# A change to a kernel

A Trainium2 kernel in raw Bass. Each change is traced through the code before it is run; then its result is given, and at the end why.

## The inputs

From the reference program:

~~~python
D_MODEL = 2048
BATCH = 1
SEQ = 256
DEPTH = 2
CHUNK = 64
HEAD_DIM = 64
N_Q_HEADS = 16
N_KV_HEADS = 2
GQA_GROUP = N_Q_HEADS // N_KV_HEADS
ATTN_WIDTH = N_Q_HEADS * HEAD_DIM
KV_WIDTH = N_KV_HEADS * HEAD_DIM
WINDOW = 128
WINDOW_CHUNKS = WINDOW // CHUNK
CONV_CH = D_MODEL - ATTN_WIDTH
CONV_WIDTH = 31
SHORT_CONV_WIDTH = 3
SHORT_CONV_CH = D_MODEL
EVEN_IN = 2 * CONV_CH + ATTN_WIDTH + 2 * KV_WIDTH
ODD_IN = 3 * SHORT_CONV_CH
D_FF = -(-8 * D_MODEL // (3 * 256)) * 256
N_EVEN = (DEPTH + 1) // 2
N_ODD = DEPTH // 2
RMS_EPS = 1e-6
LN_EPS = 1e-5
MASK_VALUE = -1e30
kernel_name = 'hybrid_conformer_swa_shortconv_encoder'
_drawn_inputs = setup_inputs
def setup_inputs(seed: int = 0) -> dict:
    key = jax.random.key(seed)
    ks = jax.random.split(key, 20)
    f32 = jnp.float32
    res_scale = (2.0 * DEPTH) ** -0.5
    def nrm(k, shape, s):
        return jax.random.normal(k, shape, f32) * s
    return {
        'x': jax.random.normal(ks[0], (BATCH, SEQ, D_MODEL), f32),
        'mix_norm_g': 1.0 + nrm(ks[1], (DEPTH, D_MODEL), 0.02),
        'ffn_norm_g': 1.0 + nrm(ks[2], (DEPTH, D_MODEL), 0.02),
        'hy_w_in': nrm(ks[3], (N_EVEN, D_MODEL, EVEN_IN), D_MODEL ** -0.5),
        'hy_w_out': nrm(ks[4], (N_EVEN, D_MODEL, D_MODEL), D_MODEL ** -0.5 * res_scale),
        'conv_dw_w': nrm(ks[5], (N_EVEN, CONV_WIDTH, CONV_CH), CONV_WIDTH ** -0.5),
        'conv_dw_b': nrm(ks[6], (N_EVEN, CONV_CH), 0.02),
        'conv_ln_g': 1.0 + nrm(ks[7], (N_EVEN, CONV_CH), 0.02),
        'conv_ln_b': nrm(ks[8], (N_EVEN, CONV_CH), 0.02),
        'q_norm_g': 1.0 + nrm(ks[9], (N_EVEN, HEAD_DIM), 0.02),
        'k_norm_g': 1.0 + nrm(ks[10], (N_EVEN, HEAD_DIM), 0.02),
        'attn_sinks': nrm(ks[11], (N_EVEN, N_Q_HEADS), 1.0),
        'sc_w_in': nrm(ks[12], (N_ODD, D_MODEL, ODD_IN), D_MODEL ** -0.5),
        'sc_conv_w': nrm(ks[13], (N_ODD, SHORT_CONV_WIDTH, SHORT_CONV_CH), SHORT_CONV_WIDTH ** -0.5),
        'sc_w_out': nrm(ks[14], (N_ODD, SHORT_CONV_CH, D_MODEL), SHORT_CONV_CH ** -0.5 * res_scale),
        'ffn_w_gate': nrm(ks[15], (DEPTH, D_MODEL, D_FF), D_MODEL ** -0.5),
        'ffn_w_up': nrm(ks[16], (DEPTH, D_MODEL, D_FF), D_MODEL ** -0.5),
        'ffn_w_down': nrm(ks[17], (DEPTH, D_FF, D_MODEL), D_FF ** -0.5 * res_scale),
    }
def setup_inputs(seed=0):
    import zlib
    import numpy as np
    out = dict(_drawn_inputs(seed))
    spreads = {}
    factors = {'mix_norm_g': 3.378,
     'ffn_norm_g': 4.727,
     'conv_dw_b': 4.867,
     'conv_ln_g': 8.0,
     'conv_ln_b': 8.0,
     'q_norm_g': 8.0,
     'k_norm_g': 8.0,
     'attn_sinks': 3.106}
    for name, (base, spread) in spreads.items():
        noise = np.random.default_rng([zlib.crc32(name.encode()), seed]).standard_normal(out[name].shape)
        drawn = base * np.exp(spread * noise) if base else spread * noise
        out[name] = __import__('jax').numpy.asarray(drawn.astype(out[name].dtype))
    for name, factor in factors.items():
        out[name] = (out[name] * factor).astype(out[name].dtype)
    return out
~~~

## The kernel

This version passes the check below. Parts that the changes do not touch are left out, as marked.

~~~python
from contextlib import ExitStack
import concourse.bass as bass
from concourse import mybir
F32 = mybir.dt.float32
F32R = mybir.dt.float32r
ALU = mybir.AluOpType
ACT = mybir.ActivationFunctionType
AX_X = mybir.AxisListType.X
P = 128
NB = 512
RING = 4
SLOT_K = 2
RMS_EPS = 1e-6
LN_EPS = 1e-5
def ds(start, size):
    return bass.ds(start, size)
class Plan:
    def __init__(self):
        self.slots = 0
        self.pair_uses = [0, 0, 0]
        self.jobs = {}
        self.groups = {}
        self.bank_uses = [0, 0]
        self.highs = {}
        self.lows = {}
    def job(self, name, pair, k_tiles):
        self.jobs[name] = (self.slots, pair, self.pair_uses[pair])
        self.slots += k_tiles // SLOT_K
        self.pair_uses[pair] += 1
    def group(self, name, high=False, low=False):
        n = len(self.groups)
        self.groups[name] = (n, n % 2, self.bank_uses[n % 2])
        self.bank_uses[n % 2] += 1
        if high:
            self.split(name, low)
    def split(self, name, low=True):
        self.highs[name] = len(self.highs)
        if low:
            self.lows[name] = len(self.lows)
def encoder_kernel(nc, x_in, w_in, w_out, sc_in, sc_out, w_gate, w_up, w_down, cols_in, tables_in, out):
    SEQ, D = x_in.shape
    FF = w_gate.shape[2]
    DEPTH = w_gate.shape[0]
    TT = SEQ // P
    KD = D // P
    KF = FF // P
    NJ = D // NB
    NF = FF // NB
    BK = NB // P
    CHUNK, HD, HQ, HKV = 64, 64, 16, 2
    GQ = HQ // HKV
    AW = HQ * HD
    CC = D - AW
    KC = CC // P
    TAPS = 31
    PAD = TAPS - 1
    KVW = HKV * HD
    assert TT == 2 and DEPTH == 2 and KVW == P and CC == 2 * NB and AW == 2 * NB
    SD = KD // SLOT_K
    SF = KF // SLOT_K
    SH = SD // 2
    MIXG, FFNG = 0, DEPTH * KD
    DWW = FFNG + DEPTH * KD
    DWB = DWW + KC * TAPS
    LNG = DWB + KC
    LNB = LNG + KC
    SCW = LNB + KC
    QG = SCW + 3 * KD
    KG = QG + HD
    SINK = KG + HD
    NCOLS = SINK + HQ
    plan = Plan()
    for b in range(NJ):
        for t in range(TT):
            plan.group(("x", 0, b, t), high=True, low=True)
    plan.job("g0", 1, KD)
    plan.job("a0", 0, KD)
    plan.job("kv", 1, KD)
# ... lines 79 to 88 left out
    P_GROUPS = (2, 4, 2, 4)
    P_BEFORE = (0, 2, 6, 8)
# ... lines 91 to 112 left out
    def plan_ffn(layer, norm_after):
        for i in range(NF):
            plan.job(("gate", layer, i), 0, KD)
            plan.job(("up", layer, i), 1, KD)
            for t in range(TT):
                plan.group(("y", layer, i, t), high=True)
        for nb in range(NJ):
            plan.job(("down", layer, nb), nb % 2, KF)
        if norm_after is not None:
            for b in range(NJ):
                for t in range(TT):
                    plan.group(("x", norm_after, b, t), high=True, low=True)
# ... lines 125 to 139 left out
    JOB, GROUP, HIGH, LOW, SLOTS = plan.jobs, plan.groups, plan.highs, plan.lows, plan.slots
    assert SLOTS % RING == 0
    assert all(JOB[("gate", la, 0)][0] % RING == 0 for la in range(DEPTH)) and JOB[("cg", 0)][0] % RING == 0
    with ExitStack() as ctx:
        def sb(name, shape, dt=F32, stack=ctx):
            return stack.enter_context(nc.sbuf_tensor(name, shape, dt))
        def sem(name):
            return ctx.enter_context(nc.semaphore(name))
        xs = sb("xs", [P, TT, D])
        xT_hi = sb("xT_hi", [P, KD, SEQ], F32R)
        xT_lo = sb("xT_lo", [P, KD, SEQ], F32R)
        w_raw = sb("w_raw", [P, RING, SLOT_K, NB])
        w_hi = sb("w_hi", [P, RING, SLOT_K, NB], F32R)
        w_lo = sb("w_lo", [P, RING, SLOT_K, NB], F32R)
        cols = sb("cols", [P, NCOLS])
        tables = sb("tables", [P, P + P + SEQ])
# ... lines 156 to 167 left out
        with ExitStack() as early:
# ... lines 169 to 183 left out
            k_gain = sb("k_gain", [P, HD], F32, early)
            qk_ms = [sb(f"qk_ms{n}", [P, TT, HKV if n == 0 else GQ], F32, early) for n in range(3)]
            qk_r = [sb(f"qk_r{n}", [P, TT, HKV if n == 0 else GQ], F32, early) for n in range(3)]
            qk_t = [sb(f"qk_t{n}", [P, TT, HKV if n == 0 else GQ], F32, early) for n in range(3)]
            top = sb("top", [P, TT, GQ], F32, early)
            neg_top = sb("neg_top", [P, TT, GQ], F32, early)
# ... lines 190 to 206 left out
        EARLY_TAPS = len(dve_taps)
        dve_taps += [(c, k) for k in range(TAPS) for c in (6, 7)]
        FIRST_TAP, SECOND_TAPS = JOB["kv"][0] + 7, JOB["q1"][0] + 7
        def products_by(s):
            if s < SECOND_TAPS:
                return max(0, min(s - FIRST_TAP + 1, TAPS))
            return TAPS + min(4 * (s - SECOND_TAPS + 1), 2 * TAPS)
        def pool_adds(n):
            return n - n // TAPS
        acc_place = {1: 0, 2: 1, 3: 0, 6: 0, 7: 1}
        pairs = [[ctx.enter_context(nc.psum_tensor(f"pair{p}_{t}", [P, NB], F32)) for t in range(TT)]
                 for p in range(3)]
        tbank = [ctx.enter_context(nc.psum_tensor(f"tbank{b}", [P, NB], F32)) for b in range(2)]
# ... lines 220 to 256 left out
        silu_done = sem("silu_done")
        c3_done = sem("c3_done")
        dve_step = sem("dve_step")
        act_step = sem("act_step")
        stored = sem("stored")
        def col(c, n=1):
            return cols[:, c:c + n]
        def tok(t):
            return slice(t * P, (t + 1) * P)
        def blk(b):
            return slice(b * NB, (b + 1) * NB)
        def bank4(b):
            return tbank[b][:, :].rearrange("p (k n) -> p k n", n=P)
        block = ctx.enter_context(nc.Block())
        @block.sync
        def _(sp):
            def place_free(s, per=0, rep=0):
                if s >= RING:
                    sp.wait_ge(w_lo_odd if s % 2 else w_lo_even, (s - RING) // 2 + 1 + (per // 2) * rep)
            def load_slot(s, source, cols_n=NB):
                r = s % RING
                sp.dma_start(w_raw[:, r, :, 0:cols_n], source).then_inc(w_loaded[r], 16)
            def load_job(s0, w, k0, slots, start, per=0, rep=0, cols_n=NB, swap=False):
                view = w.rearrange("(k p) n -> p k n", p=P)[:, :, ds(start, cols_n)]
                for q in ([1, 0] if swap else [0, 1]) + list(range(2, slots)):
                    k = k0 + SLOT_K * q
                    if swap and q == 1:
                        place_free(s0, per, rep)
                    if not (swap and q == 0):
                        place_free(s0 + q, per, rep)
                    load_slot(s0 + q, view[:, k:k + SLOT_K, :], cols_n)
            first = w_in.rearrange("(k p) n -> p k n", p=P)
            for b in range(NJ):
                sp.dma_start(xs[:, :, blk(b)],
                             x_in.rearrange("(t p) n -> p t n", p=P)[:, :, blk(b)]).then_inc(x_loaded[b], 16)
                if b:
                    load_slot(b - 1, first[:, SLOT_K * (b - 1):SLOT_K * b, ds(CC, NB)])
            starts = {"g0": CC, "a0": 0, "kv": 2 * CC + AW, "q0": 2 * CC, "g1": CC + NB, "a1": NB,
                      "q1": 2 * CC + NB}
            for name, start in starts.items():
                s0, done = JOB[name][0], NJ - 1 if name == "g0" else 0
                load_job(s0 + done, w_in, SLOT_K * done, SD - done, start, cols_n=2 * KVW if name == "kv" else NB)
            for g in range(HKV):
                for nb in range(NJ):
                    load_job(JOB[("attn_out", g, nb)][0], w_out, KC + KC // 2 * g, SH // 2, nb * NB)
            for nb in range(NJ):
                load_job(JOB[("conv_out", nb)][0], w_out, 0, SH, nb * NB)
            def ffn(layer):
                s0 = JOB[("gate", layer, 0)][0]
                with sp.Fori(1, NF + 1) as n:
                    i = n - 1
                    load_job(s0, w_gate[layer], 0, SD, i * NB, 2 * SD, i)
                    load_job(s0 + SD, w_up[layer], 0, SD, i * NB, 2 * SD, i)
                for nb in range(NJ):
                    load_job(JOB[("down", layer, nb)][0], w_down[layer], 0, SF, nb * NB)
            ffn(0)
            s0 = JOB[("cg", 0)][0]
            with sp.Fori(1, NJ + 1) as n:
                j = n - 1
                load_job(s0, sc_in, 0, SD, j * NB + D, 3 * SD, j)
                load_job(s0 + SD, sc_in, 0, SD, j * NB + 2 * D, 3 * SD, j)
                load_job(s0 + 2 * SD, sc_in, 0, SD, j * NB, 3 * SD, j, swap=True)
            for nb in range(NJ):
                load_job(JOB[("sc_out", nb)][0], sc_out, 0, SD, nb * NB)
            ffn(1)
            for nb in range(NJ):
                _, pair, uses = JOB[("down", 1, nb)]
                sp.wait_ge(pair_read[pair], uses + 1)
                sp.dma_start(out.rearrange("(t p) n -> p t n", p=P)[:, :, blk(nb)],
                             xs[:, :, blk(nb)]).then_inc(stored, 16)
            sp.wait_ge(stored, 16 * NJ)
        @block.gpsimd
        def _(pool):
            nc.gpsimd.memset(ones[:, :], 1.0 / CC).then_inc(ones_ready, 1)
            def low(s, place):
                pool.wait_ge(w_hi_ready, s + 1)
                nc.gpsimd.tensor_tensor(w_lo[:, place, :, :], w_raw[:, place, :, :],
                                        w_hi[:, place, :, :].bitcast(F32), ALU.subtract).then_inc(w_lo_odd, 1)
            def add_taps(a, b):
                for n in range(a, min(b, len(pool_taps))):
                    c, k = pool_taps[n]
                    if k == 0:
                        continue
                    pool.wait_ge(product_ready, n + 1)
                    if k > 1:
                        pool.wait_ge(pool_tap_done, pool_adds(n - 1))
                    nc.gpsimd.tensor_tensor(cv[:, c, :], products[:, n % 4, :], cv[:, c, :],
                                            ALU.add).then_inc(pool_tap_done, 1)
# ... lines 345 to 352 left out
        def _(pe):
            def slots(job, q0, q1, hi, lo, k0=0, per=0, rep=0, pair_per=0, n=NB, last=None):
                s0, pair, uses = JOB[job]
                last = q1 if last is None else last
                if q0 == 0 and (uses or pair_per):
                    pe.wait_ge(pair_read[pair], uses + pair_per * rep)
                for q in range(q0, q1):
                    s = s0 + q
                    r = s % RING
                    pe.wait_ge(w_lo_odd if s % 2 else w_lo_even, s // 2 + 1 + (per // 2) * rep)
                    for kk in range(SLOT_K):
                        k = k0 + SLOT_K * q + kk
                        first, end = (q == 0 and kk == 0), (q == last - 1 and kk == SLOT_K - 1)
                        for t in range(TT):
                            o = pairs[pair][t][:, 0:n]
                            nc.tensor.matmul(o, hi[:, k, tok(t)], w_hi[:, r, kk, 0:n], start=first, stop=False)
                            nc.tensor.matmul(o, hi[:, k, tok(t)], w_lo[:, r, kk, 0:n], start=False, stop=False)
                            mm = nc.tensor.matmul(o, lo[:, k, tok(t)], w_hi[:, r, kk, 0:n], start=False, stop=end)
                    mm.then_inc(w_used, 1)
            def bank_free(group, per=0, rep=0):
                _, b, uses = GROUP[group]
                if uses:
                    pe.wait_ge(t_read[b], uses + per * rep)
                return b
            def transposes(group, sources, per=0, rep=0):
                b = bank_free(group, per, rep)
                for n, source in enumerate(sources):
                    mm = nc.tensor.transpose(tbank[b][:, n * P:(n + 1) * P], source, ident)
                mm.then_inc(t_ready, 1)
            def x_transposes(norm, b):
                for t in range(TT):
                    transposes(("x", norm, b, t),
                               [xs[:, t, b * NB + k * P:b * NB + (k + 1) * P] for k in range(BK)])
            def x_split(norm, b):
                pe.wait_ge(lo_ready, LOW[("x", norm, b, TT - 1)] + 1)
            def read_out(job, per=0, rep=0):
                _, pair, uses = JOB[job]
                pe.wait_ge(pair_read[pair], uses + 1 + per * rep)
            def block_transposes(name, source, per=0, rep=0):
                for t in range(TT):
                    transposes(name + (t,), [source[:, t, k * P:(k + 1) * P] for k in range(BK)], per, rep)
            pe.wait_ge(tables_loaded, 16)
            def x_arrived(b):
                pe.wait_ge(x_loaded[b], 16)
                x_transposes(0, b)
            x_arrived(0)
            x_arrived(1)
            def keys_of(t):
                return P if t == 0 else SEQ
            def query_transposes(g):
                pe.wait_ge(qk_normed, 2 + g)
                for t in range(TT):
                    transposes(("qT", g, t), [q_tok[:, t, (4 * g + j) * P:(4 * g + j + 1) * P] for j in range(4)])
            def score_products(hh):
                g, t = hh // 2, hh % 2
                _, b, uses = GROUP[("qT", g, t)]
                pe.wait_ge(t_read[b], uses + 1)
                for r in range(4):
                    b = bank_free(("sc", hh, r))
                    e = r % 2
                    for m in range(2):
                        mm = nc.tensor.matmul(tbank[b][:, m * SEQ:m * SEQ + keys_of(t)],
                                              qT[e * HD:(e + 1) * HD, 4 * g + 2 * (r // 2) + m, tok(t)],
                                              kT[e * HD:(e + 1) * HD, g, 0:keys_of(t)], start=True, stop=True)
                    mm.then_inc(t_ready, 1)
            def prob_transposes(hh, r):
                kb = 1 + hh % 2
                per = 4 // kb
                transposes(("p", hh, r), [scores[hh % 2][:, per * r + m, c * P:(c + 1) * P]
                                          for m in range(per) for c in range(kb)])
# ... lines 423 to 437 left out
            def attend(hh):
                pe.wait_ge(p_ready, hh + 1)
                prob_transposes(hh, 0)
                for r in range(P_GROUPS[hh]):
                    if r + 1 < P_GROUPS[hh]:
                        prob_transposes(hh, r + 1)
                    if r == 0 and hh:
                        pe.wait_ge(o_ready, hh)
                    value_products(hh, r)
            def heads_transposes(g):
                for t in range(TT):
                    pe.wait_ge(o_ready, 2 * g + t + 1)
                    transposes(("o", g, t), [mixed[:, t, k * P:(k + 1) * P] for k in range(4)])
            for b in range(NJ):
                x_split(0, b)
                slots("g0", 2 * b, 2 * b + 2, xT_hi, xT_lo, last=SD)
                if b + 2 < NJ:
                    x_arrived(b + 2)
# ... lines 456 to 482 left out
            def attn_out(g, nb, q0, q1):
                slots(("attn_out", g, nb), q0, q1, mT_hi, mT_lo, k0=KC + KC // 2 * g, last=2)
            def heads_split(g):
                for t in range(TT):
                    _, b, uses = GROUP[("o", g, t)]
                    pe.wait_ge(t_read[b], uses + 1)
# ... lines 489 to 505 left out
            for c in range(KC):
                if (c, TAPS - 1) in dve_taps:
                    pe.wait_ge(tap_done, dve_taps.index((c, TAPS - 1)) + 1)
                else:
                    pe.wait_ge(pool_tap_done, pool_adds(pool_taps.index((c, TAPS - 1))))
                mm = nc.tensor.matmul(tbank[b][:, 0:SEQ], ones[:, :], cv[:, c, :], start=(c == 0), stop=(c == KC - 1))
# ... lines 512 to 518 left out
            for nb in range(NJ):
                job = ("conv_out", nb)
                if nb == 0:
                    for q in range(SH):
                        pe.wait_ge(lo_ready, LOW[("ln", q)] + 1)
                        slots(job, q, q + 1, mT_hi, mT_lo, last=SH)
                else:
                    slots(job, 0, 2, mT_hi, mT_lo, last=SH)
                    read_out(("conv_out", nb - 1))
                    x_transposes(1, nb - 1)
                    slots(job, 2, SH, mT_hi, mT_lo)
            def first_block(job, norm, last_out, last=SD):
                for b in range(2):
                    x_split(norm, b)
                    slots(job, 2 * b, 2 * b + 2, xT_hi, xT_lo, last=last)
                read_out(last_out)
                x_transposes(norm, NJ - 1)
                x_split(norm, 2)
                slots(job, 4, 6, xT_hi, xT_lo, last=last)
                x_split(norm, 3)
                slots(job, 6, SD, xT_hi, xT_lo)
            def ffn(layer, norm, last_out, norm_after):
# ... lines 541 to 582 left out
            for nb in range(NJ):
# ... lines 584 to 587 left out
                if nb == 0:
# ... lines 589 to 592 left out
                    slots(job, 6, SD, zT_hi, zT_lo)
                else:
                    read_out(("sc_out", nb - 1))
                    x_transposes(3, nb - 1)
# ... lines 597 to 599 left out
        def _(act):
            steps = [0]
            def link(ins):
                steps[0] += 1
                ins.then_inc(act_step, 1)
                act.wait_ge(act_step, steps[0])
            def highs(s_from, s_to, per=0, rep=0):
                for s in range(s_from, min(s_to, SLOTS)):
                    r = s % RING
                    act.wait_ge(w_loaded[r], 16 * (s // RING + 1) + (16 * per // RING) * rep)
                    if s >= RING:
                        act.wait_ge(w_used, s - RING + 1 + per * rep)
                    nc.scalar.activation(w_hi[:, r, :, :], w_raw[:, r, :, :], ACT.Copy).then_inc(w_hi_ready, 1)
            def job_done(job, per=0, rep=0, slots=SD):
                s0, pair, _ = JOB[job]
                act.wait_ge(w_used, s0 + slots + per * rep)
                return pair
            def high_of_scaled(name, dest, k, t, per=0, rep=0, bank_per=0, scaled_t=None):
                _, b, uses = GROUP[name]
                act.wait_ge(t_read[b], uses + 1 + bank_per * rep)
                nc.scalar.activation(dest[:, k, tok(t)], scaled[:, t, :, :], ACT.Copy).then_inc(hi_ready, 1)
            def x_highs(norm, b):
                for t in range(TT):
                    high_of_scaled(("x", norm, b, t), xT_hi, slice(BK * b, BK * (b + 1)), t)
            def high_of_group(name, dest, k, t, per=0, rep=0):
                n, b, _ = GROUP[name]
                act.wait_ge(t_ready, n + 1 + per * rep)
                nc.scalar.activation(dest[:, k, tok(t)], bank4(b), ACT.Copy).then_inc(hi_ready, 1)
            def copy_group(name, dest):
                n, b, _ = GROUP[name]
                act.wait_ge(t_ready, n + 1)
                src = tbank[b][:, :]
                if len(dest.shape) == 3:
                    src = src.rearrange("p (k n) -> p k n", n=dest.shape[2])
                nc.scalar.activation(dest, src, ACT.Copy).then_inc(t_read[b], 1)
            def x_squares(b):
                for t in range(TT):
                    link(nc.scalar.activation(junk[:, :], xs[:, t, blk(b)], ACT.Square,
                                              accum_out=sumsq[:, t, b:b + 1]))
                if b == NJ - 1:
                    nc.scalar.activation(junk[:, :], xs[:, 0, blk(b)], ACT.Copy).then_inc(sumsq_ready, 1)
            def norm_root(norm):
                act.wait_ge(meansq_ready, norm + 1)
                nc.scalar.activation(root[:, :], meansq[:, :], ACT.Sqrt).then_inc(root_ready, 1)
            def read_pair(job, func, dest, width=NB, per=0, rep=0):
                pair = job_done(job, per, rep)
                for t in range(TT):
                    ins = nc.scalar.activation(dest[:, t, 0:width], pairs[pair][t][:, 0:width], func,
                                               scale=rstd[:, t:t + 1])
                ins.then_inc(pair_read[pair], 1)
            act.dma_start(tables[:, :], tables_in).then_inc(tables_loaded, 16)
            act.dma_start(cols[:, :], cols_in).then_inc(cols_loaded, 16)
            x_highs(0, 0)
            highs(0, 1)
            x_highs(0, 1)
            highs(1, 2)
            x_highs(0, 2)
            highs(2, 4)
            x_highs(0, 3)
            for b in range(NJ):
                act.wait_ge(x_loaded[b], 16)
                x_squares(b)
            norm_root(0)
            def read_by_other(job):
                _, pair, uses = JOB[job]
                act.wait_ge(pair_read[pair], uses + 1)
            def tap_products(a, b):
                for n in range(a, min(b, len(pool_taps))):
                    c, k = pool_taps[n]
                    u, w = uT[:, c, k:k + SEQ], col(DWW + c * TAPS + k)
                    if k == 0:
                        nc.scalar.activation(cv[:, c, :], u, ACT.Identity, bias=col(DWB + c),
                                             scale=w).then_inc(product_ready, 1)
                        continue
                    if n >= 5:
                        act.wait_ge(pool_tap_done, pool_adds(n - 4))
                    nc.scalar.activation(products[:, n % 4, :], u, ACT.Copy, scale=w).then_inc(product_ready, 1)
            def highs_and_taps(s_from, s_to):
                for s in range(s_from, s_to):
                    highs(s, s + 1)
                    tap_products(products_by(s - 1), products_by(s))
            def root_of(n):
                act.wait_ge(qk_ms_ready, n + 1)
                nc.scalar.activation(qk_r[n][:, :, :], qk_ms[n][:, :, :], ACT.Sqrt).then_inc(qk_root_ready, 1)
            def query_squares(g):
                part = q_tok[:, :, g * NB:(g + 1) * NB]
                _, pair, uses = JOB[f"q{g}"]
                act.wait_ge(pair_read[pair], uses + 1)
                nc.scalar.activation(q_sq, part, ACT.Square).then_inc(q_sq_ready, 1)
            def exps(hh):
                t = hh % 2
                keys = P if t == 0 else SEQ
                act.wait_ge(top_ready, hh + 1)
                for j in range(GQ):
                    s = scores[t][:, j, 0:keys]
                    nc.scalar.activation(s, s, ACT.Exp, bias=neg_top[:, t, j:j + 1], accum_out=den[:, t, j:j + 1])
                nc.scalar.activation(sink_e[:, t, :], sink_d[:, t, :], ACT.Exp).then_inc(p_ready, 1)
            def prob_copies(hh):
                for r in range(P_GROUPS[hh]):
                    n = P_BEFORE[hh] + r
                    if r >= 2 or hh in (1, 3):
                        act.wait_ge(pv_done, n - 1)
                    copy_group(("p", hh, r), gated[:, n % 2, :])
            def heads_highs(g):
                for t in range(TT):
                    high_of_group(("o", g, t), mT_hi, slice(KC + 4 * g, KC + 4 * g + 4), t)
            def query_copies(g):
                for t in range(TT):
                    copy_group(("qT", g, t), qT[:, 4 * g:4 * g + 4, tok(t)])
            highs(4, 11)
            act.wait_ge(rstd_ready, 1)
            read_pair("g0", ACT.Sigmoid, gated)
            kv0, q00, g10, a10, q10 = (JOB[n][0] for n in ("kv", "q0", "g1", "a1", "q1"))
            ao0, ao1, co0 = JOB[("attn_out", 0, 0)][0], JOB[("attn_out", 1, 0)][0], JOB[("conv_out", 0)][0]
            highs(11, kv0 + 7)
            act.wait_ge(pad_ready, 1)
            for t in range(TT):
                copy_group(("u", 0, t), uT[:, 0:BK, PAD + t * P:PAD + (t + 1) * P])
            for t in range(TT):
                _, b, uses = GROUP[("u", 0, t)]
                act.wait_ge(t_read[b], uses + 1)
            highs_and_taps(kv0 + 7, q00 + 3)
            read_pair("kv", ACT.Copy, kv_tok, 2 * KVW)
            highs_and_taps(q00 + 3, q00 + 6)
            root_of(0)
            highs_and_taps(q00 + 6, g10 + 1)
            copy_group("kT", kT[:, :, :].rearrange("p g n -> p (g n)"))
            highs_and_taps(g10 + 1, g10 + 3)
            read_pair("q0", ACT.Copy, q_tok[:, :, 0:NB])
            query_squares(0)
            highs_and_taps(g10 + 3, g10 + 4)
            root_of(1)
            highs_and_taps(g10 + 4, g10 + 7)
            query_copies(0)
            highs_and_taps(g10 + 7, a10 + 1)
            exps(0)
            highs_and_taps(a10 + 1, a10 + 3)
            exps(1)
            highs_and_taps(a10 + 3, a10 + 5)
            prob_copies(0)
            highs_and_taps(a10 + 5, a10 + 7)
            prob_copies(1)
            read_by_other("a0")
            act.wait_ge(pv_done, P_BEFORE[2])
            read_pair("g1", ACT.Sigmoid, gated)
# ... lines 745 to 780 left out
            link(nc.scalar.activation(idle[:, :], meansq[:, :], ACT.Silu))
            highs(s0 + 3, s0 + 4)
            for q in range(KC // 2):
                act.wait_ge(ln_scaled, q + 1)
# ... lines 785 to 792 left out
            for nb in range(1, NJ):
                after = s0 + SH * nb + 2
                highs(at, after + 3)
                at = after + 3
                x_highs(1, nb - 1)
                x_squares(nb - 1)
            def first_block(s0, at, norm):
                highs(at, s0 + 7)
                x_highs(norm, NJ - 1)
                x_squares(NJ - 1)
                norm_root(norm)
                highs(s0 + 7, s0 + SD + 3)
                act.wait_ge(rstd_ready, norm + 1)
            def ffn(layer, norm, at, norm_after):
                s0 = JOB[("gate", layer, 0)][0]
                first_block(s0, at, norm)
                read_pair(("gate", layer, 0), ACT.Silu, gated)
                highs(s0 + SD + 3, s0 + 2 * SD + 4)
                with act.Fori(1, NF) as i:
                    highs(s0 + 4, s0 + 7, 2 * SD, i)
                    for t in range(TT):
                        high_of_group(("y", layer, 0, t), yT_hi, ds(BK * (i - 1), BK), t, TT, i - 1)
                    highs(s0 + 7, s0 + SD + 3, 2 * SD, i)
                    act.wait_ge(pair_read[1], JOB[("up", layer, 0)][2] + i)
                    read_pair(("gate", layer, 0), ACT.Silu, gated, NB, 2 * SD, i)
                    highs(s0 + SD + 3, s0 + 2 * SD + 4, 2 * SD, i)
                at = s0 + 2 * SD * NF + 4
                for nb in range(NJ):
                    after = JOB[("down", layer, nb)][0] + 4
                    highs(at, after + 3)
                    at = after + 3
                    if nb == 0:
                        for t in range(TT):
                            high_of_group(("y", layer, NF - 1, t), yT_hi, slice(KF - BK, KF), t)
                    elif norm_after is not None:
                        x_highs(norm_after, nb - 1)
                        x_squares(nb - 1)
                return at
            at = ffn(0, 1, at, 2)
            s0 = JOB[("cg", 0)][0]
            def mixer_block(rep, from_c):
# ... lines 834 to 836 left out
                read_pair(("cg", 0), ACT.Copy, gated, NB, per, rep)
                highs(s0 + SD + 3, s0 + 2 * SD + 7, per, rep)
                if from_c:
                    act.wait_ge(c3_done, 3 * BK * rep)
                for t in range(TT):
                    n, b, _ = GROUP[("c", 0, t)]
                    act.wait_ge(t_ready, n + 1 + 2 * TT * rep)
                    nc.scalar.activation(cT[:, :, 2 + t * P:2 + (t + 1) * P], bank4(b),
                                         ACT.Copy).then_inc(t_read[b], 1)
                highs(s0 + 2 * SD + 7, s0 + 3 * SD + 3, per, rep)
                pair = JOB[("bg", 0)][1]
                act.wait_ge(w_used, s0 + 3 * SD + per * rep)
# ... lines 849 to 851 left out
                ins.then_inc(pair_read[pair], 1)
                highs(s0 + 3 * SD + 3, s0 + 3 * SD + 4, per, rep)
            first_block(s0, at, 2)
            mixer_block(0, False)
            with act.Fori(1, NJ) as j:
                highs(s0 + 4, s0 + 7, 3 * SD, j)
                for t in range(TT):
                    high_of_scaled(("z", 0, t), zT_hi, ds(BK * (j - 1), BK), t, rep=j - 1, bank_per=2)
                highs(s0 + 7, s0 + SD + 3, 3 * SD, j)
                mixer_block(j, True)
            at = s0 + 3 * SD * NJ + 4
            for nb in range(NJ):
                after = JOB[("sc_out", nb)][0] + 4
                highs(at, after + 3)
                at = after + 3
                if nb == 0:
                    for t in range(TT):
                        high_of_scaled(("z", NJ - 1, t), zT_hi, slice(KD - BK, KD), t)
                else:
                    x_highs(3, nb - 1)
                    x_squares(nb - 1)
            at = ffn(1, 3, at, None)
            highs(at, SLOTS)
        @block.vector
        def _(dve):
            steps = [0]
            def link(ins):
                steps[0] += 1
                ins.then_inc(dve_step, 1)
                dve.wait_ge(dve_step, steps[0])
            def lows(s_from, s_to, per=0, rep=0):
                for s in range(s_from + s_from % 2, min(s_to, SLOTS), 2):
                    r = s % RING
                    dve.wait_ge(w_hi_ready, s + 1 + per * rep)
                    nc.vector.tensor_tensor(w_lo[:, r, :, :], w_raw[:, r, :, :],
                                            w_hi[:, r, :, :].bitcast(F32), ALU.subtract).then_inc(w_lo_even, 1)
            def gain(norm, b):
                base = (MIXG if norm % 2 == 0 else FFNG) + (norm // 2) * KD
                return col(base + BK * b, BK).unsqueeze(2).to_broadcast([P, BK, P])
            def x_split(norm, b):
                for t in range(TT):
                    n, bank, _ = GROUP[("x", norm, b, t)]
                    dve.wait_ge(t_ready, n + 1)
                    if LOW[("x", norm, b, t)] >= TT:
                        dve.wait_ge(lo_ready, LOW[("x", norm, b, t)] - TT + 1)
                    nc.vector.tensor_tensor(scaled[:, t, :, :], bank4(bank), gain(norm, b),
                                            ALU.mult).then_inc(t_read[bank], 1)
                for t in range(TT):
                    k = slice(BK * b, BK * (b + 1))
                    dve.wait_ge(hi_ready, HIGH[("x", norm, b, t)] + 1)
                    nc.vector.tensor_tensor(xT_lo[:, k, tok(t)], scaled[:, t, :, :],
                                            xT_hi[:, k, tok(t)].bitcast(F32), ALU.subtract).then_inc(lo_ready, 1)
            def low_of_group(name, hi, lo, k, t, per=0, rep=0, bank_per=0):
                _, b, _ = GROUP[name]
                dve.wait_ge(hi_ready, HIGH[name] + 1 + per * rep)
                nc.vector.tensor_tensor(lo[:, k, tok(t)], bank4(b), hi[:, k, tok(t)].bitcast(F32),
                                        ALU.subtract).then_inc(t_read[b], 1)
            def newton_root(value, r, tmp):
                link(nc.vector.reciprocal(r, r))
                link(nc.vector.tensor_tensor(tmp, r, r, ALU.mult))
                link(nc.vector.scalar_tensor_tensor(tmp, tmp, -0.5, value, ALU.mult, ALU.mult))
            def newton_step(dest, r, tmp):
                return nc.vector.scalar_tensor_tensor(dest, tmp, 1.5, r, ALU.add, ALU.mult)
            def norm_stats(norm):
                dve.wait_ge(sumsq_ready, norm + 1)
                link(nc.vector.reduce_sum(meansq[:, :], sumsq[:, :, :], AX_X))
                nc.vector.tensor_scalar(meansq[:, :], meansq[:, :], 1.0 / D, RMS_EPS, ALU.mult,
                                        ALU.add).then_inc(meansq_ready, 1)
                dve.wait_ge(root_ready, norm + 1)
                newton_root(meansq[:, :], root[:, :], newton[:, :])
                newton_step(rstd[:, :], root[:, :], newton[:, :]).then_inc(rstd_ready, 1)
                dve.wait_ge(rstd_ready, norm + 1)
            def multiply_pair(job, per=0, rep=0, bank_per=0):
                s0, pair, _ = JOB[job]
                dve.wait_ge(w_used, s0 + SD + per * rep)
                for t in range(TT):
                    ins = nc.vector.scalar_tensor_tensor(mixed[:, t, :], pairs[pair][t][:, :], rstd[:, t:t + 1],
                                                         gated[:, t, :], ALU.mult, ALU.mult)
                ins.then_inc(pair_read[pair], 1)
            def add_pair(job, nb, slots):
                s0, pair, _ = JOB[job]
                dve.wait_ge(w_used, s0 + slots)
                for t in range(TT):
                    ins = nc.vector.tensor_tensor(xs[:, t, blk(nb)], pairs[pair][t][:, :], xs[:, t, blk(nb)], ALU.add)
                ins.then_inc(pair_read[pair], 1)
            before = {step: n for n, step in enumerate(dve_taps)}
            def conv_taps(a, b):
                b = min(b, len(dve_taps))
                for n in range(a, b):
                    c, k = dve_taps[n]
                    w = col(DWW + c * TAPS + k)
                    place = acc_place[c]
                    acc = conv_acc[:, place * SEQ:(place + 1) * SEQ]
                    u = uT[:, c, k:k + SEQ]
                    if k == 0:
                        if n >= 2:
                            dve.wait_ge(tap_done, n)
                        nc.vector.tensor_scalar(acc, u, w, col(DWB + c), ALU.mult, ALU.add).then_inc(tap_done, 1)
                    else:
                        dve.wait_ge(tap_done, before[(c, k - 1)] + 1)
                        dest = cv[:, c, :] if k == TAPS - 1 else acc
                        nc.vector.scalar_tensor_tensor(dest, u, w, acc, ALU.mult, ALU.add).then_inc(tap_done, 1)
                return b
            link(nc.vector.memset(uT[:, :, 0:PAD], 0.0))
            nc.vector.memset(junk[:, 0:2], 0.0).then_inc(pad_ready, 1)
            dve.wait_ge(cols_loaded, 16)
            x_split(0, 0)
            lows(0, 1)
            x_split(0, 1)
            x_split(0, 2)
            lows(2, 3)
            x_split(0, 3)
            norm_stats(0)
            def read_by_other(job):
                _, pair, uses = JOB[job]
                dve.wait_ge(pair_read[pair], uses + 1)
            def heads_of(x):
                return x.rearrange("p (h d) -> p h d", d=HD)
            def inverse_roots(n):
                ms, r, tmp = (x[n][:, :, :] for x in (qk_ms, qk_r, qk_t))
                nc.vector.tensor_scalar(ms, ms, 1.0 / HD, RMS_EPS, ALU.mult, ALU.add).then_inc(qk_ms_ready, 1)
                dve.wait_ge(qk_root_ready, n + 1)
                newton_root(ms, r, tmp)
                link(newton_step(r, r, tmp))
            def key_norms():
                read_by_other("kv")
                sq = k_twice[:, :, :, 0, :]
                keys = kv_tok[:, :, 0:KVW].rearrange("p t (h d) -> p t h d", d=HD)
                link(nc.vector.tensor_tensor(sq, keys, keys, ALU.mult))
                link(nc.vector.reduce_sum(qk_ms[0][:, :, :], sq, AX_X))
                link(nc.vector.tensor_scalar(k_gain[:, :], col(KG, HD), HD ** -0.5, None, ALU.mult))
                link(nc.vector.tensor_tensor(k_gain[:, :], k_gain[:, :], col(QG, HD), ALU.mult))
                inverse_roots(0)
                for t in range(TT):
                    ins = nc.vector.tensor_tensor(keys[:, t, :, :], keys[:, t, :, :],
                                                  qk_r[0][:, t, :].unsqueeze(2).to_broadcast([P, HKV, HD]), ALU.mult)
                link(ins)
                for t in range(TT):
                    for w in range(2):
                        ins = nc.vector.tensor_tensor(k_twice[:, t, :, w, :], keys[:, t, :, :],
                                                      k_gain[:, :].unsqueeze(1).to_broadcast([P, HKV, HD]), ALU.mult)
                ins.then_inc(qk_normed, 1)
            def query_norms(g):
                dve.wait_ge(q_sq_ready, g + 1)
                for t in range(TT):
                    ins = nc.vector.reduce_sum(qk_ms[1 + g][:, t, :], heads_of(q_sq[:, t, :]), AX_X)
                link(ins)
                inverse_roots(1 + g)
                for t in range(TT):
                    q3 = heads_of(q_tok[:, t, g * NB:(g + 1) * NB])
                    ins = nc.vector.tensor_tensor(q3, q3, qk_r[1 + g][:, t, :].unsqueeze(2).to_broadcast([P, GQ, HD]),
                                                  ALU.mult)
                ins.then_inc(qk_normed, 1)
            def score_rows(hh):
                g, t = hh // 2, hh % 2
                keys = P if t == 0 else SEQ
                if hh >= 2:
                    dve.wait_ge(t_ready, GROUP[("p", hh - 2, P_GROUPS[hh - 2] - 1)][0] + 1)
                for r in range(4):
                    n, b, _ = GROUP[("sc", hh, r)]
                    dve.wait_ge(t_ready, n + 1)
                    for m in range(2):
                        j = 2 * (2 * (r // 2) + m) + r % 2
                        slope = 2.0 ** (-8.0 * (g * GQ + j + 1) / HQ)
                        ins = nc.vector.scalar_tensor_tensor(scores[t][:, j, 0:keys], dist[t], -slope,
                                                             tbank[b][:, m * SEQ:m * SEQ + keys], ALU.mult, ALU.add)
                    ins.then_inc(t_read[b], 1)
                for r in range(2, 4):
                    _, b, uses = GROUP[("sc", hh, r)]
                    dve.wait_ge(t_read[b], uses + 1)
                sink = col(SINK + g * GQ, GQ)
                link(nc.vector.reduce_max(top[:, t, :], scores[t][:, :, 0:keys], AX_X))
                link(nc.vector.tensor_tensor(top[:, t, :], top[:, t, :], sink, ALU.max))
                link(nc.vector.tensor_scalar(neg_top[:, t, :], top[:, t, :], -1.0, None, ALU.mult))
                nc.vector.tensor_tensor(sink_d[:, t, :], sink, neg_top[:, t, :], ALU.add).then_inc(top_ready, 1)
            def heads_out(hh):
                t = hh % 2
                dve.wait_ge(p_ready, hh + 1)
                link(nc.vector.tensor_tensor(rden[:, t, :], den[:, t, :], sink_e[:, t, :], ALU.add))
                link(nc.vector.reciprocal(rden[:, t, :], rden[:, t, :]))
                dve.wait_ge(pv_done, P_BEFORE[hh] + P_GROUPS[hh])
                nc.vector.tensor_tensor(heads_of(mixed[:, t, :]), heads_of(heads_acc[:, :]),
                                        rden[:, t, :].unsqueeze(2).to_broadcast([P, GQ, HD]),
                                        ALU.mult).then_inc(o_ready, 1)
            def heads_lows(g):
                for t in range(TT):
                    low_of_group(("o", g, t), mT_hi, mT_lo, slice(KC + 4 * g, KC + 4 * g + 4), t)
            def lows_and_taps(s_from, s_to, taps, each, end):
                for s in range(s_from, s_to, 2):
                    lows(s, s + 2)
                    taps = conv_taps(taps, min(taps + each, end))
                return taps
            kv0, q00, g10, a10, q10 = (JOB[n][0] for n in ("kv", "q0", "g1", "a1", "q1"))
            ao0, ao1, co0 = JOB[("attn_out", 0, 0)][0], JOB[("attn_out", 1, 0)][0], JOB[("conv_out", 0)][0]
            lows(4, kv0 + 4)
            read_by_other("g0")
            multiply_pair("a0")
            lows(kv0 + 4, kv0 + 8)
            for t in range(TT):
                _, b, uses = GROUP[("u", 0, t)]
                dve.wait_ge(t_read[b], uses + 1)
            taps = lows_and_taps(kv0 + 8, kv0 + 12, 0, 3, EARLY_TAPS)
            key_norms()
            taps = lows_and_taps(q00 + 4, g10 + 4, taps, 6, EARLY_TAPS)
            query_norms(0)
            taps = lows_and_taps(g10 + 4, g10 + 10, taps, 7, EARLY_TAPS)
            score_rows(0)
            taps = lows_and_taps(g10 + 10, g10 + 12, taps, 5, EARLY_TAPS)
            score_rows(1)
            taps = lows_and_taps(a10 + 4, a10 + 6, taps, 9, EARLY_TAPS)
            heads_out(0)
            taps = lows_and_taps(a10 + 6, a10 + 8, taps, 8, EARLY_TAPS)
            heads_out(1)
            taps = lows_and_taps(q10, q10 + 2, taps, 6, EARLY_TAPS)
            heads_lows(0)
            taps = lows_and_taps(q10 + 2, q10 + 4, taps, 6, EARLY_TAPS)
            read_by_other("g1")
            multiply_pair("a1")
            taps = lows_and_taps(q10 + 4, q10 + 8, taps, 9, EARLY_TAPS)
            for t in range(TT):
                _, b, uses = GROUP[("u", 1, t)]
                dve.wait_ge(t_read[b], uses + 1)
            END = len(dve_taps)
            taps = lows_and_taps(ao0, ao0 + 4, taps, 7, END)
            query_norms(1)
            lows(ao0 + 4, ao0 + 6)
            add_pair(("attn_out", 0, 0), 0, 2)
            taps = conv_taps(taps, taps + 3)
            lows(ao0 + 6, ao0 + 8)
            add_pair(("attn_out", 0, 1), 1, 2)
            taps = conv_taps(taps, taps + 3)
            score_rows(2)
            lows(ao1, ao1 + 2)
            add_pair(("attn_out", 0, 2), 2, 2)
            score_rows(3)
            lows(ao1 + 2, ao1 + 4)
            add_pair(("attn_out", 0, 3), 3, 2)
            taps = conv_taps(taps, taps + 8)
# ... lines 1090 to 1125 left out
            for nb in range(NJ):
                done = s0 + SH * (nb + 1)
                lows(at, done + 3)
                add_pair(("conv_out", nb), nb, SH)
                at = done + 3
                if nb < NJ - 1:
                    lows(at, done + 5)
                    at = done + 5
                    x_split(1, nb)
            def first_block(s0, at, norm):
                lows(at, s0 + 7)
                x_split(norm, NJ - 1)
                norm_stats(norm)
                return s0 + 7
            def ffn(layer, norm, at, norm_after):
                s0 = JOB[("gate", layer, 0)][0]
                at = first_block(s0, at, norm)
                lows(at, s0 + 2 * SD + 3)
                dve.wait_ge(pair_read[0], JOB[("gate", layer, 0)][2] + 1)
                multiply_pair(("up", layer, 0))
                with dve.Fori(1, NF) as i:
                    lows(s0 + 4, s0 + 7, 2 * SD, i)
                    for t in range(TT):
                        low_of_group(("y", layer, 0, t), yT_hi, yT_lo, ds(BK * (i - 1), BK), t, TT, i - 1)
                    lows(s0 + 8, s0 + 2 * SD + 3, 2 * SD, i)
                    dve.wait_ge(pair_read[0], JOB[("gate", layer, 0)][2] + 1 + i)
                    multiply_pair(("up", layer, 0), 2 * SD, i)
                at = s0 + 2 * SD * NF + 4
                for nb in range(NJ):
                    d0 = JOB[("down", layer, nb)][0]
                    lows(at, d0 + 7)
                    at = d0 + 8
                    if nb == 0:
                        for t in range(TT):
                            low_of_group(("y", layer, NF - 1, t), yT_hi, yT_lo, slice(KF - BK, KF), t)
                    elif norm_after is not None:
                        x_split(norm_after, nb - 1)
                    lows(at, d0 + SF + 3)
                    at = d0 + SF + 3
                    add_pair(("down", layer, nb), nb, SF)
# ... lines 1166 to 1170 left out
            def gate_block(j, rep, k):
                for t in range(TT):
                    n, b, _ = GROUP[("z", j, t)]
                    dve.wait_ge(t_ready, n + 1 + 2 * TT * rep)
                    nc.vector.tensor_tensor(scaled[:, t, :, :], bank4(b), zc[:, :, tok(t)],
                                            ALU.mult).then_inc(t_read[b], 1)
                for t in range(TT):
                    dve.wait_ge(hi_ready, HIGH[("z", j, t)] + 1 + TT * rep)
                    nc.vector.tensor_tensor(zT_lo[:, k, tok(t)], scaled[:, t, :, :],
                                            zT_hi[:, k, tok(t)].bitcast(F32), ALU.subtract).then_inc(lo_ready, 1)
            def mixer_block(rep):
                per = 3 * SD
                dve.wait_ge(pair_read[0], JOB[("cg", 0)][2] + 1 + rep)
                multiply_pair(("cu", 0), per, rep)
                lows(s0 + 2 * SD + 4, s0 + 2 * SD + 7, per, rep)
                for t in range(TT):
                    _, b, uses = GROUP[("c", 0, t)]
                    dve.wait_ge(t_read[b], uses + 1 + 2 * rep)
                for tap in range(3):
                    for k in range(BK):
                        w = cols[:, ds(SCW + k * 3 + tap + 3 * BK * rep, 1)]
                        src = cT[:, k, tap:tap + SEQ]
                        if tap:
                            dve.wait_ge(c3_done, BK * (tap - 1) + k + 1 + 3 * BK * rep)
                            ins = nc.vector.scalar_tensor_tensor(zc[:, k, :], src, w, zc[:, k, :], ALU.mult, ALU.add)
                        else:
                            ins = nc.vector.tensor_scalar(zc[:, k, :], src, w, None, ALU.mult)
                        ins.then_inc(c3_done, 1)
                lows(s0 + 2 * SD + 8, s0 + 3 * SD + 4, per, rep)
            lows(at, s0 + 2 * SD + 3)
            mixer_block(0)
            with dve.Fori(1, NJ) as j:
                lows(s0 + 4, s0 + 7, 3 * SD, j)
                dve.wait_ge(c3_done, 3 * BK * j)
                gate_block(0, j - 1, ds(BK * (j - 1), BK))
                lows(s0 + 8, s0 + 2 * SD + 3, 3 * SD, j)
                mixer_block(j)
            at = s0 + 3 * SD * NJ + 4
            for nb in range(NJ):
                o0 = JOB[("sc_out", nb)][0]
                lows(at, o0 + 7)
                at = o0 + 8
                if nb == 0:
                    dve.wait_ge(c3_done, 3 * BK * NJ)
                    gate_block(NJ - 1, 0, slice(KD - BK, KD))
                else:
                    x_split(3, nb - 1)
                lows(at, o0 + SD + 3)
                at = o0 + SD + 3
                add_pair(("sc_out", nb), nb, SD)
            ffn(1, 3, at, None)
def _columns(np, v):
    def feature_major(a):
        a = np.asarray(a)
        lead, feats = a.shape[:-1], a.shape[-1]
        return a.reshape(-1, feats // 128, 128)
    def plain(a):
        a = feature_major(a)
        return a.transpose(2, 0, 1).reshape(128, -1)
    def taps(a):
        a = feature_major(a)
        return a.transpose(2, 1, 0).reshape(128, -1)
    def shared(a):
        return np.broadcast_to(np.asarray(a).reshape(1, -1), (128, np.asarray(a).size))
# ... lines 1235 to 1238 left out
def _tables(np):
    chunk, far = 64, 1e33
    parts = [np.eye(128)]
    for q0, keys in ((0, 128), (128, 256)):
        q, k = np.arange(q0, q0 + 128)[:, None], np.arange(keys)[None, :]
        seen = (k // chunk == q // chunk) | (k // chunk == q // chunk - 1)
        parts.append(np.where(seen, np.abs(q - k), far))
    return np.concatenate(parts, axis=1).astype(np.float32)
def kernel(**inputs):
# ... lines 1248 to 1259 left out
    args = [nc.dram_tensor(name, a.shape, mb.dt.from_np(a.dtype), kind="ExternalInput").ap()
            for name, a in arrays.items()]
    shape = v["x"].shape
    out = nc.dram_tensor("out_y", shape[1:], mb.dt.float32, kind="ExternalOutput").ap()
# ... lines 1264 to 1267 left out
~~~

## The check

Each version is built for the chip and then run in the instruction-level simulator with its race detector on. The run must end, and the outputs must be finite and agree with the reference within bounds. A version can fail by a data race, a semaphore race, a deadlock, NaN or inf, wrong values, a read of memory that it has not written, or a refusal by the build. The simulator fills memory that was never written with NaN and refuses most reads of bytes that still belong to an earlier tile.

## Change 1, to the kernel above

~~~diff
--- before.py
+++ after.py
@@ -289,12 +289,11 @@
             for b in range(NJ):
                 sp.dma_start(xs[:, :, blk(b)],
                              x_in.rearrange("(t p) n -> p t n", p=P)[:, :, blk(b)]).then_inc(x_loaded[b], 16)
-                if b:
-                    load_slot(b - 1, first[:, SLOT_K * (b - 1):SLOT_K * b, ds(CC, NB)])
+                load_slot(b, first[:, SLOT_K * b:SLOT_K * (b + 1), ds(CC, NB)])
             starts = {"g0": CC, "a0": 0, "kv": 2 * CC + AW, "q0": 2 * CC, "g1": CC + NB, "a1": NB,
                       "q1": 2 * CC + NB}
             for name, start in starts.items():
-                s0, done = JOB[name][0], NJ - 1 if name == "g0" else 0
+                s0, done = JOB[name][0], NJ if name == "g0" else 0
                 load_job(s0 + done, w_in, SLOT_K * done, SD - done, start, cols_n=2 * KVW if name == "kv" else NB)
             for g in range(HKV):
                 for nb in range(NJ):
@@ -649,13 +648,10 @@
                 ins.then_inc(pair_read[pair], 1)
             act.dma_start(tables[:, :], tables_in).then_inc(tables_loaded, 16)
             act.dma_start(cols[:, :], cols_in).then_inc(cols_loaded, 16)
-            x_highs(0, 0)
             highs(0, 1)
-            x_highs(0, 1)
-            highs(1, 2)
-            x_highs(0, 2)
-            highs(2, 4)
-            x_highs(0, 3)
+            for b in range(NJ):
+                x_highs(0, b)
+                highs(max(2 * b, 1), 2 * b + 2)
             for b in range(NJ):
                 act.wait_ge(x_loaded[b], 16)
                 x_squares(b)
@@ -706,7 +702,7 @@
             def query_copies(g):
                 for t in range(TT):
                     copy_group(("qT", g, t), qT[:, 4 * g:4 * g + 4, tok(t)])
-            highs(4, 11)
+            highs(8, 11)
             act.wait_ge(rstd_ready, 1)
             read_pair("g0", ACT.Sigmoid, gated)
             kv0, q00, g10, a10, q10 = (JOB[n][0] for n in ("kv", "q0", "g1", "a1", "q1"))
@@ -955,12 +951,10 @@
             link(nc.vector.memset(uT[:, :, 0:PAD], 0.0))
             nc.vector.memset(junk[:, 0:2], 0.0).then_inc(pad_ready, 1)
             dve.wait_ge(cols_loaded, 16)
-            x_split(0, 0)
             lows(0, 1)
-            x_split(0, 1)
-            x_split(0, 2)
-            lows(2, 3)
-            x_split(0, 3)
+            for b in range(NJ):
+                x_split(0, b)
+                lows(max(2 * b, 1), 2 * b + 1)
             norm_stats(0)
             def read_by_other(job):
                 _, pair, uses = JOB[job]
@@ -1043,7 +1037,7 @@
                 return taps
             kv0, q00, g10, a10, q10 = (JOB[n][0] for n in ("kv", "q0", "g1", "a1", "q1"))
             ao0, ao1, co0 = JOB[("attn_out", 0, 0)][0], JOB[("attn_out", 1, 0)][0], JOB[("conv_out", 0)][0]
-            lows(4, kv0 + 4)
+            lows(8, kv0 + 4)
             read_by_other("g0")
             multiply_pair("a0")
             lows(kv0 + 4, kv0 + 8)
~~~

### Trace

1. Hunks in order.
 - SP, input loop: `load_slot(b, ...)` for every b; touches `w_raw` places 0..3, `w_loaded[0..3]`, rows 2b and 2b+1 of `first`.
 - SP, `starts` loop: `done` becomes `NJ` for g0; moves the first slot and K index of that job.
 - ACT prologue: `highs` moved among the `x_highs` calls; touches `w_hi`, `w_hi_ready`, `w_used`, `w_loaded`.
 - ACT later: `highs(4, 11)` becomes `highs(8, 11)`.
 - DVE prologue: `lows` moved among the `x_split` calls; touches `w_lo`, `w_lo_even`.
 - DVE later: `lows(4, kv0 + 4)` becomes `lows(8, kv0 + 4)`.

2. Slot coverage on SP. D=2048 gives KD=16, SD=8, NJ=4. The loop loads slots 0, 1, 2, 3 with K tiles 0-1, 2-3, 4-5, 6-7. Then `load_job(s0 + 4, w_in, 8, 4, ...)` runs q = 0, 1, 2, 3 with `k = k0 + SLOT_K * q` = 8, 10, 12, 14, into slots 4..7. No slot is loaded twice or skipped. a0 begins at slot 8 with done = 0, as before.

3. Does the missing `place_free` in the direct `load_slot(3, ...)` let it overwrite something? `place_free` waits only for `s >= RING`, and RING is 4, so slots 0..3 are first uses of four different places. Slot 4 goes through `load_job`, where `place_free(4)` waits `w_lo_even` >= 1. Slot 5 waits `w_lo_odd` >= 1, slot 6 `w_lo_even` >= 2, slot 7 `w_lo_odd` >= 2. Each count is the low of the slot four earlier in that place.

4. Can two DMAs share `w_loaded[0]` in flight, which the Trainium skill's DMA page warns about for a shared semaphore? Slot 4 is issued after `w_lo_even` >= 1. That low waited `w_hi_ready` >= 1, whose activation waited `w_loaded[0]` >= 16. The first DMA had its full 16 before the second was issued. Places 1, 2 and 3 have the same chain, the odd ones through Pool's `w_lo_odd`.

5. Coverage on ACT. `highs(0, 1)` gives slot 0. b=0: `highs(1, 2)` gives 1. b=1: `highs(2, 4)` gives 2, 3. b=2: 4, 5. b=3: 6, 7. Later `highs(8, 11)` gives 8, 9, 10, then `highs(11, kv0 + 7)` continues. Order stays ascending, so `w_hi_ready` >= s+1 still means slot s.

6. Coverage on DVE. `lows(0, 1)` gives slot 0. b=0: `lows(1, 1)` starts its range at 1 + 1%2 = 2 and ends at 1, so it is empty. b=1: `lows(2, 3)` gives 2. b=2: `lows(4, 5)` gives 4. b=3: `lows(6, 7)` gives 6. `lows(8, kv0 + 4)` starts at 8. Does the n-th increment of `w_lo_even` still mean slot 2(n-1)? Slots 0, 2, 4, 6, 8 in that order keep it so.

7. Startup order: can DVE and ACT block each other? DVE waits `cols_loaded` (a DMA ACT issues ahead of everything), then `w_hi_ready` >= 1. ACT's first compute is `highs(0, 1)`, which needs only `w_loaded[0]` >= 16, loaded by SP without a wait. DVE then does the two multiplications of `x_split(0, 0)`: PE groups 0 and 1 give `t_ready` 1, 2 after `x_loaded[0]` and `tables_loaded`. These raise `t_read[0]`, `t_read[1]` to 1; ACT's `x_highs(0, 0)` runs, `hi_ready` reaches 2, DVE writes the lows, `lo_ready` reaches 2. The circle does not close.

8. Trip b=1. ACT has done `highs(1, 2)` on `w_loaded[1]` alone. PE groups 2, 3 need `t_read` >= 1 each, present. DVE multiplies, ACT splits, then `highs(2, 4)` needs only `w_loaded[2]`, `w_loaded[3]` = 16. DVE's `lows(2, 3)` waits `w_hi_ready` >= 3, which arrives.

9. Trip b=2, where `highs` first has to wait on PE. Groups 4, 5 come from `x_arrived(2)`, after `slots("g0", 0, 2)`. Those matmuls need `lo_ready` >= 2, `w_lo_even` >= 1, and `w_lo_odd` >= 1 (Pool's low of slot 1, on `w_hi_ready` >= 2). All are earlier than this trip. So `w_used` reaches 2, and `t_ready` reaches 6. ACT does `x_highs(0, 2)` and then `highs(4, 6)`: slot 4 wants `w_used` >= 1 and `w_loaded[0]` >= 32; slot 5 wants `w_used` >= 2 and `w_loaded[1]` >= 32. The SP conditions from step 3 are met. DVE's `lows(4, 5)` wants `w_hi_ready` >= 5, given after `x_highs(0, 2)`, whose own need is DVE's already executed multiplications.

10. Trip b=3. Groups 6, 7 follow `slots("g0", 2, 4)`: `lo_ready` >= 4, `w_lo_even` >= 2, `w_lo_odd` >= 2, with slot 3's high done in step 8. `w_used` becomes 4. Transposes want `t_read` >= 3 in each bank, made by `x_split(0, 2)`. Then `highs(6, 8)` wants `w_used` >= 3 and 4, plus 32 in `w_loaded[2]` and `[3]`; SP's waits of 2 are satisfied. DVE's slot 6 wants 7 from `w_hi_ready`. PE finishes slots 4..7 on `lo_ready` 6 and 8 and four lows of each parity.

11. Does `norm_stats(0)` on DVE hold up something ACT needs first? ACT does all `x_squares` and `norm_root(0)` before `highs(8, 11)`. `sumsq_ready` comes without DVE, `meansq_ready` from DVE, `root_ready` from ACT. After that slot 8 wants `w_used` >= 5 and `w_loaded[0]` >= 48; SP issued it on `w_lo_even` >= 3, slot 4's low. Slots 9 and 10 want `w_used` 6 and 7, all in g0, which no longer depends on anything after `norm_stats`.

12. Could an earlier `w_hi` or `w_lo` write race PE? The write of slot 4's `w_hi` follows `w_used` >= 1, attached to the last matmul of slot 0; the Trainium skill's TensorE page says matmuls complete in program order, so the earlier reads are done too. DVE's `w_lo` write for slot 4 follows `w_hi_ready` >= 5, hence the same wait. Slot 0's low, the other reader of `w_hi`, precedes those matmuls by `w_lo_even`.

13. `scaled` is rewritten by DVE for block b only after `lo_ready` of block b-1, and that low had waited `hi_ready`, ACT's read. Moving `lows` between blocks removes none of these waits. `junk` is written by `x_squares` still after `x_highs`, whose `t_read` came from DVE after its `junk` memset; DVE's queue is FIFO.

14. Pool's sequence of odd lows is in left-out lines. The printed `low` depends on `w_hi_ready` alone, in unchanged ascending order, so it can only be satisfied earlier; the unseen lines are not relied on further. No shapes, operands, space or arithmetic change.

15. Weighing: no fault was met. The riskiest new access is `highs(4, 6)` inside the input loop, because ACT now waits on PE there before `x_highs(0, 3)`. It is closed by PE's `slots("g0", 2 * b, 2 * b + 2, ...)` for b=0, which stands before `x_arrived(2)` and needs only slots 0 and 1 and block 0. The forecast is that the version passes.

Verdict before the run: it passes the check (chance of passing: 95 in 100).

### Result

The version passed the check.

## Why change 1 passed

A near version deadlocked:

~~~text
DeadlockException: Deadlock detected!
simulate(): machine quiescent with 40 timeline(s) still parked — deadlock:
  core 0 I-1022: parked on SemWait { wait: SyncWait { sync_type: semaphore, id: 110, ant_name: Some("w_hi_ready"), wait_mode: sem_ge_imm, wait_value: Some(4), wait_reg: None }, receive_overhead_ns: 35 }
  core 0 I-1443: parked on SemWait { wait: SyncWait { sync_type: semaphore, id: 118, ant_name: Some("t_read0"), wait_mode: sem_ge_imm, wait_value: Some(2), wait_reg: None }, receive_overhead_ns: 29 }
[cut]
~~~

From that version to this one:

~~~diff
--- before.py
+++ after.py
@@ -952,7 +952,8 @@
             nc.vector.memset(junk[:, 0:2], 0.0).then_inc(pad_ready, 1)
             dve.wait_ge(cols_loaded, 16)
+            lows(0, 1)
             for b in range(NJ):
-                lows(2 * b, 2 * b + 1)
                 x_split(0, b)
+                lows(max(2 * b, 1), 2 * b + 1)
             norm_stats(0)
             def read_by_other(job):
~~~

The place most likely to break is the DVE prologue. The rule comes from the code: DVE may not wait for a high that ACT issues behind a split still owed by DVE. ACT runs `x_highs(0, b)` before `highs(max(2 * b, 1), 2 * b + 2)`, and `x_highs` waits for `t_read`, which DVE raises in `x_split(0, b)`. In the passing version `x_split(0, b)` stands before `lows(max(2 * b, 1), 2 * b + 1)`. Only `lows(0, 1)` comes first, and it matches ACT's leading `highs(0, 1)`.

The near version put `lows(2 * b, 2 * b + 1)` ahead of the split. Trip 0 works. On trip 1 DVE waits for `w_hi_ready` >= 3 while ACT has made only highs 0 and 1. ACT's `x_highs(0, 1)` waits for `t_read0` >= 2, which only the blocked `x_split(0, 1)` would give.

The message shows a wait for `t_read0` at 2. That value fits ACT there and also PE's `bank_free` for group 4, so the engine is not pinned. The wait for `w_hi_ready` at 4 is likely Pool's low of slot 3, a bystander. DVE's own wait at 3 is not in the printed part.

On a chip. No chip run of this version is shown, and a pass in the simulator leaves that open.

The trace in hindsight. The forecast was right. Steps 7 to 10 decided it: they follow DVE's multiplications, `t_read`, ACT's split and then the later highs, which is the chain the near version cut. Step 9 states the closing fact for trip 2, that the need of `x_highs(0, 2)` is DVE's "already executed multiplications". Step 6 lists the lows in order but does not say that their place after `x_split` matters.

One detail in step 7 is false: `cols_loaded` is "a DMA ACT issues ahead of everything", but the `tables` DMA is issued before it. Nothing depends on that.

Step 14 leaves Pool's calls to left-out lines. The passing run settles that doubt for this check.

To carry over. When weight-slot work is interleaved with block splits on two engines, write both queues side by side per trip and check that no engine waits for a high that the other issues behind a split the first still owes.
